# A change to a kernel

A Trainium2 kernel in raw Bass. Each change is traced through the code before it is run; then its result is given, and at the end why.

## The inputs

From the reference program:

~~~python
D_MODEL = 1024
BATCH = 1
SEQ = 256
DEPTH = 1
N_NSA_HEADS = 8
N_KV_HEADS = 2
GQA_GROUP = N_NSA_HEADS // N_KV_HEADS
HEAD_DIM = 64
NSA_WIDTH = N_NSA_HEADS * HEAD_DIM
KV_WIDTH = N_KV_HEADS * HEAD_DIM
N_BRANCHES = 3
N_GATES = N_BRANCHES * N_NSA_HEADS
CMP_BLOCK = 32
CMP_STRIDE = 16
CMP_HIDDEN = 4 * HEAD_DIM
SLC_BLOCK = 64
SLC_TOPK = 16
N_LOCAL_BLOCKS = 2
WINDOW = 512
Q_BLOCK = 128
GMLP_WIDTH = D_MODEL - NSA_WIDTH
N_GMLP_GROUPS = 8
GMLP_GROUP_DIM = GMLP_WIDTH // N_GMLP_GROUPS
GMLP_CHUNK = 128
IN_WIDTH = NSA_WIDTH + 6 * KV_WIDTH + N_GATES + 2 * GMLP_WIDTH
D_FF = ((8 * D_MODEL + 3 * 256 - 1) // (3 * 256)) * 256
N_BUCKETS = 32
REL_MAX_DISTANCE = 128
RMS_EPS = 1e-6
LN_EPS = 1e-5
gather_blocks = jax.vmap(jax.vmap(lambda blocks, ix: blocks[ix]))
CHUNK = 64
EPS = 1e-6
ATTN_HEADS = 16
Q_RANK = 256
KV_RANK = 128
IDX_HEADS = 16
IDX_DIM = 64
TOPK_MAX = 256
NUM_BUCKETS = 32
MAX_DISTANCE = 128
D_INNER = 2 * D_MODEL
SSD_HEADDIM = 64
SSD_GROUPS = 8
def setup_inputs(seed=0):
    out = dict(first_inputs(seed))
    for name, value in second_inputs(seed + 1).items():
        if name != "x":
            out[name + "_2"] = value
    return out
def setup_inputs(seed=0):
    import zlib
    import numpy as np
    out = dict(_drawn_inputs(seed))
    spreads = {}
    factors = {'cmp_pos_k': 8.0,
     'gmlp_ln_b': 6.46,
     'ada_b_2': 2.821,
     'pre_norm_mix_2': 3.737,
     'post_norm_mix_2': 6.491,
     'pre_norm_ffn_2': 4.632,
     'post_norm_ffn_2': 6.746,
     'q_norm_2': 8.0,
     'kv_norm_2': 8.0,
     'rel_bias_2': 7.071,
     'kidx_norm_2': 8.0,
     'conv_b_2': 8.0,
     'd_skip_2': 200.0,
     'ssd_norm_2': 6.615}
    for name, (base, spread) in spreads.items():
        noise = np.random.default_rng([zlib.crc32(name.encode()), seed]).standard_normal(out[name].shape)
        drawn = base * np.exp(spread * noise) if base else spread * noise
        out[name] = jnp.asarray(drawn.astype(out[name].dtype))
    for name, factor in factors.items():
        out[name] = (out[name] * factor).astype(out[name].dtype)
    return out
~~~

## The kernel

This version passes the check below. Parts that the changes do not touch are left out, as marked.

~~~python
from contextlib import ExitStack
import numpy as np
import concourse.bass as bass
from concourse import mybir
F32 = mybir.dt.float32
F32R = mybir.dt.float32r
BF16 = mybir.dt.bfloat16
I32 = mybir.dt.int32
ALU = mybir.AluOpType
ACT = mybir.ActivationFunctionType
AX = mybir.AxisListType
P = 128
S = 256
# ... lines 14 to 19 stand in the diff
KV1 = G1 * DH
NCMP, CSTRIDE, CBLOCK = 15, 16, 32
NCP = 16
# ... lines 23 to 34 left out
DI = 2048
KI = DI // P
# ... lines 37 to 39 left out
RING = 4
UNIT = 1024
AHEAD = 2
def shape_constants():
    r = np.arange(P)
    ident = np.eye(P, dtype=np.float32)
# ... lines 46 to 53 left out
    lo[16], hi[16] = 2.0e9, -2.0e9
    cols = np.zeros((P, 4), np.float32)
# ... lines 56 to 61 stand in the diff
        hot[max(b for b in range(32) if T5_FIRST[b] <= S - 1 - c), c] = 1.0
    return np.ascontiguousarray(mats, np.float32), hot
def at(i, per, const):
    return const if i is None else i * per + const
# ... lines 66 to 69 left out
def _emit(nc, ctx, a, out):
    def sem(name):
        return ctx.enter_context(nc.semaphore(name))
    def sb(name, shape, dt=F32, where=ctx):
        return where.enter_context(nc.sbuf_tensor(name, shape, dt))
    bank = [ctx.enter_context(nc.psum_tensor(f"bank{i}", [P, 512], F32)) for i in range(8)]
    bank3 = [b[:, :].rearrange("p (a n) -> p a n", a=2) for b in bank]
    w_raw = sb("w_raw", [P, RING, UNIT])
    w_hi = sb("w_hi", [P, RING, UNIT], F32R)
    w_lo = sb("w_lo", [P, RING, UNIT], F32R)
    h_hi = sb("h_hi", [P, KD, S], F32R)
    h_lo = sb("h_lo", [P, KD, S], F32R)
    ff_hi = sb("ff_hi", [P, KF, S], F32R)
    ff_lo = sb("ff_lo", [P, KF, S], F32R)
    xT = sb("xT", [P, KD, S])
    work = sb("work", [P, KD, S])
    mT = sb("mT", [P, KD, S])
# ... lines 87 to 97 stand in the diff
    p1 = ExitStack()
    x_tok = sb("x_tok", [P, TT, D], F32, p1)
    table1 = sb("table1", [32, H1], F32, p1)
    toep = sb("toep", [P, H1, TOEP], F32, p1)
    w_gates = sb("w_gates", [P, KD, 24], F32, p1)
# ... lines 103 to 122 left out
    hot = zu[:, :, :].rearrange("p t s -> p (t s)")[0:32, 0:2 * S]
    bias_row = wsT[:, :, :].rearrange("p g t -> p (g t)")[0:H1, 0:2 * S]
# ... lines 125 to 127 left out
    mix = x_tok[:, :, :].rearrange("p t d -> p (t d)").rearrange("p (k s) -> p k s", k=KD)
# ... lines 129 to 139 left out
    szT = sb("szT", [P, KI, S], F32, p2)
# ... lines 141 to 155 left out
    mT_flat = mT[:, :, :].rearrange("p k s -> p (k s)")
# ... lines 157 to 186 left out
    xsT = sb("xsT", [P, KI, S], F32, pb)
    x_dt = sb("x_dt", [P, TT, DI], F32, pb)
    bT = sb("bT", [P, NG, S], F32, pb)
    cT = sb("cT", [P, NG, S], F32, pb)
    cbm = var_sd[:, :, :].rearrange("p a s -> p (a s)")[:, 0:384]
    pb.close()
    p2.close()
# ... lines 194 to 201 stand in the diff
            self.n, self.ks, self.reader = n, ks, reader
            self.u0, self.b0 = Stream.units, Stream.blocks
            self.act0, self.dve0 = Stream.act_blocks, Stream.dve_blocks
# ... lines 205 to 208 left out
    s_kc = Stream(1, (4, 4), "dve")
    s_in = Stream(8, (4, 4), "act")
    s_cmp = Stream(2, (4, 4, 4, 4), "act")
    s_wo = Stream(4, (4, 4), "act")
    s_gu = Stream(22, (4, 4), "pair")
    s_dn = Stream(4, (4, 4, 4, 4, 4, 2), "act")
# ... lines 215 to 222 left out
    s_os = Stream(4, (4, 4, 4, 4), "dve")
    s_wo2 = Stream(4, (4, 4), "act")
    s_gu2 = Stream(22, (4, 4), "pair")
    s_dn2 = Stream(4, (4, 4, 4, 4, 4, 2), "act")
# ... lines 227 to 229 left out
    act_read, dve_read = sem("act_read"), sem("dve_read")
    act_own, dve_own, pool_own = sem("act_own"), sem("dve_own"), sem("pool_own")
    consts_in, rows_in, x_in, hot_in = sem("consts_in"), sem("rows_in"), sem("x_in"), sem("hot_in")
# ... lines 233 to 237 left out
                                             sem("ssd_in"), sem("uv_in"))
    out_done = sem("out_done")
# ... lines 240 to 247 stand in the diff
    tblk_hi_ready, tblk_lo_ready = sem("tblk_hi_ready"), sem("tblk_lo_ready")
    hid_ready, kcvc_mm, kcvc_ready = sem("hid_ready"), sem("kcvc_mm"), sem("kcvc_ready")
# ... lines 250 to 269 left out
    xs_T, xs_ready, cb_mm, cb_ready, ud_ready, seg_mm, dec_ready, m_mat, y_mm, y_ready = (
        sem("xs_T"), sem("xs_ready"), sem("cb_mm"), sem("cb_ready"), sem("ud_ready"),
        sem("seg_mm"), sem("dec_ready"), sem("m_mat"), sem("y_mm"), sem("y_ready"))
    y_gain, y_hi, y_lo, mix2_ready = sem("y_gain"), sem("y_hi"), sem("y_lo"), sem("mix2_ready")
    out_T, out_act, out_ready = sem("out_T"), sem("out_act"), sem("out_ready")
    C_MIX, C_MIXP, C_FFN, C_FFNP, C_MIX2, C_MIXP2, C_FFN2, C_FFNP2, C_C = (8 * i for i in range(9))
# ... lines 276 to 281 stand in the diff
        def v(name):
            x = a[name]
            return (x if len(x.shape) == 1 else x.rearrange("a n -> (a n)")).rearrange(
                "(t p) -> t p", p=P)
        for c, name in ((C_MIX, "norm_mix_pre"), (C_MIXP, "norm_mix_post"), (C_FFN, "norm_ffn_pre"),
                        (C_FFNP, "norm_ffn_post"), (C_MIX2, "pre_norm_mix_2"),
                        (C_MIXP2, "post_norm_mix_2"), (C_FFN2, "pre_norm_ffn_2"),
                        (C_FFNP2, "post_norm_ffn_2"), (C_C, "c_2"), (C_SSD, "ssd_norm_2"),
                        (C_CONVB, "conv_b_2"), (C_QN, "q_norm_2")):
            x = v(name)
            yield rows[c:c + x.shape[0], 0, :], x
        ki = a["kidx_norm_2"].rearrange("(a n) -> a n", a=1)
        yield rows[C_KI:C_KI + 1, 0, 0:64], ki
        yield rows[C_KI:C_KI + 1, 0, 64:128], ki
        yield rows[:, 1, :], a["conv_w_2"].rearrange("w (t p) -> (w t) p", p=P)
        yield rows[0:48, 2, :], v("ada_b_2")
        yield rows[POS_K:POS_K + 16, 2, :], a["cmp_pos_k"][0].rearrange("(t a) d -> t (a d)", a=2)
        yield rows[POS_V:POS_V + 16, 2, :], a["cmp_pos_v"][0].rearrange("(t a) d -> t (a d)", a=2)
    n_rows_dma = 18
    w_in, w_in2 = a["w_in"][0], a["w_in_2"]
    TILES1 = [(h, qt) for hp in range(H1 // 2) for qt in range(TT) for h in (2 * hp, 2 * hp + 1)]
# ... lines 303 to 309 stand in the diff
                sp.wait_ge(hi_ready, at(i, per, u - RING + 1))
                sp.wait_ge(lo_ready, at(i, per, u - RING + 1))
            sp.dma_start(dst, src.rearrange("(k p) c -> p k c", p=P)).then_inc(landed[u % RING], 16)
        def load_block(st, b, w, c0, i=None, per=0, ci=0, ncol=256):
# ... lines 314 to 351 left out
        load_stream(s_gb, w_in2, 7664)
        load_stream(s_os, a["w_o_ssd_2"], 0)
# ... lines 354 to 372 stand in the diff
                       ).then_inc(gates_in, 16)
        for n, name in enumerate(("cmp_w2_k", "cmp_w2_v")):
# ... lines 375 to 381 left out
        for t, name in ((ln_g, "gmlp_ln_g"), (ln_b, "gmlp_ln_b")):
            pool.dma_start(t[:, :], bass.AP(a[name].tensor, 0, [[0, P], [1, GW]])).then_inc(ln_in, 16)
        pool.wait_ge(bias_ready, 1)
        pool.dma_start(bias_dram, bias_row[:, :]).then_inc(bias_out, 16)
        pool.wait_ge(bias_out, 16)
        pool.wait_ge(x_T, 2)
# ... lines 388 to 394 stand in the diff
                if c or i is not None:
                    pool.wait_ge(ada_used, at(i, per, 8 * c + 2 * j - 6))
                pool.dma_start(ada_raw[:, j, :].rearrange("p (k c) -> p k c", k=2),
                               ada[:, 2 * j:2 * j + 2, bass.ds(at(i, 512, 512 * c), 512)]
                               ).then_inc(ada_in[j], 16)
# ... lines 400 to 406 stand in the diff
        pool.dma_start(pos_i[:, S:S + TT], a["positions_2"][0].rearrange("(t p) -> p t", p=P),
                       allow_slow_non_contiguous=True).then_inc(pos_in, 16)
# ... lines 409 to 411 left out
        pool.dma_start(dt_bias[:, :], bass.AP(a["dt_bias_2"].tensor, 0, [[0, P], [1, HS]])).then_inc(ssd_in, 16)
        pool.dma_start(a_row[:, :], bass.AP(a["a_log_2"].tensor, 0, [[0, P], [1, HS]])).then_inc(ssd_in, 16)
# ... lines 414 to 421 left out
        pool.affine_select(out=pick[:, :], in_=pick[:, :], pattern=[[1, 16 * P]], compare_op=ALU.is_ge,
                           fill=0.0, base=0, channel_multiplier=-16).then_inc(pool_own, 1)
        pool.wait_ge(pool_own, 2)
        pool.affine_select(out=pick[:, :], in_=pick[:, :], pattern=[[-1, 16 * P]], compare_op=ALU.is_ge,
                           fill=0.0, base=15, channel_multiplier=16).then_inc(pick_ready, 1)
# ... lines 427 to 434 left out
    def _(act):
        own, done_units = [0], [0]
        def link(ins):
            own[0] += 1
            ins.then_inc(act_own, 1)
            act.wait_ge(act_own, own[0])
        def split(i, per, u, n=UNIT):
            act.wait_ge(landed[u % RING], at(i, 4 * per, 16 * (u // RING + 1)))
            if u >= RING:
                act.wait_ge(unit_used, at(i, per, u - RING + 1))
            act.activation(w_hi[:, u % RING, 0:n], w_raw[:, u % RING, 0:n], ACT.Copy).then_inc(hi_ready, 1)
# ... lines 446 to 449 left out
        def before_block(st, b):
            end = st.u0 + (b + 1) * len(st.ks)
            split_to(end + AHEAD)
            act.wait_ge(unit_used, end)
        def loop_block(st, b, i, blocks_per_turn=2):
            n = len(st.ks)
            for j in range(n):
                split(i, n * blocks_per_turn, st.u0 + b * n + AHEAD + j)
# ... lines 458 to 481 stand in the diff
                act.wait_ge(dve_read, at(i, 1, st.dve0))
                act.activation(silu_g[:, :, :], bank3[st.b0 % 2], ACT.Silu).then_inc(act_read, 1)
                for j in range(2):
                    split(i, 4, st.u0 + 4 + j)
                act.wait_ge(dve_read, at(i, 1, st.dve0 + 1))
# ... lines 487 to 501 stand in the diff
            src = bank3[(s_in.b0 + b) % 2]
            for g in range(G1):
                for half in range(2):
                    act.activation(kdup[64 * half:64 * half + 64, g, br, :],
                                   src[64 * g:64 * g + 64, 0, :], ACT.Copy)
            act.activation(v_tok[:, :, br * KV1:(br + 1) * KV1],
                           src[:, 1, :].rearrange("p (t d) -> p t d", t=TT), ACT.Copy
                           ).then_inc(act_read, 1)
        read_kv(0, 0)
        for b in (1, 2):
            before_block(s_in, b)
            act.activation(qT[:, 2 * b - 2:2 * b, :], bank3[(s_in.b0 + b) % 2], ACT.Copy,
                           scale=DH ** -0.5).then_inc(act_read, 1)
        read_kv(3, 1)
        for b in (4, 5):
            before_block(s_in, b)
            act.activation(gv[:, :, 256 * (b - 4):256 * (b - 3)], bank3[(s_in.b0 + b) % 2],
                           ACT.Gelu_apprx_tanh).then_inc(act_read, 1)
        for b in (6, 7):
            before_block(s_in, b)
            act.activation(zu[:, 2 * (b - 6):2 * (b - 5), :], bank3[(s_in.b0 + b) % 2],
                           ACT.Gelu_apprx_tanh).then_inc(act_read, 1)
# ... lines 524 to 533 left out
        act.activation(ln_st[:, :, 2:3], ln_st[:, :, 1:2], ACT.Sqrt).then_inc(ln_sd, 1)
        act.wait_ge(kcvc_mm, 1)
        act.activation(kc_dup[:, :], bank[6][:, 0:2 * NCMP], ACT.Copy)
        act.activation(vc[:, :, :], bank[6][0:NCMP, 128:256].rearrange("p (g d) -> p g d", g=2),
                       ACT.Copy).then_inc(kcvc_ready, 1)
        for n in range(len(TILES1) + 1):
            if n < len(TILES1):
                nk = P * (TILES1[n][1] + 1)
                act.wait_ge(max_ready, n + 1)
                for br, (c0, cn) in enumerate(((0, NCMP), (NCP, nk), (NCP + S, nk))):
                    ins = act.activation(probs[:, n % 2, c0:c0 + cn], probs[:, n % 2, c0:c0 + cn], ACT.Exp,
                                         bias=st1[:, n % 2, 0, br:br + 1],
                                         accum_out=st1[:, n % 2, 1, br:br + 1])
                ins.then_inc(exp_ready, 1)
            if n >= 1:
                m = n - 1
                half, qt = TILES1[m][0] % 2, TILES1[m][1]
# ... lines 551 to 553 left out
                act.activation(pT[0:NCMP, m % 2, 0, :], bank[4 + half][0:NCMP, P:2 * P], ACT.Copy)
                act.activation(pT[:, m % 2, 1:3 + 2 * qt, :],
# ... lines 556 to 576 stand in the diff
                if b == 0:
                    act.activation(junk[:, t, :], bank3[s_lat.b0 % 2][:, t, :], ACT.Square,
                                   accum_out=st2[:, t, 0:1])
                else:
                    act.activation(junk[:, 2 + t, 0:CKV], bank3[(s_lat.b0 + 1) % 2][:, t, 0:CKV], ACT.Square,
# ... lines 582 to 586 left out
        act.activation(st2[:, :, 6:9], st2[:, :, 3:6], ACT.Sqrt).then_inc(lat_sd, 1)
        act.wait_ge(qn_ready, 1)
        act.activation(ff_hi[:, 0:2, :], rn[:, :, :], ACT.Copy).then_inc(qn_hi, 1)
        for b in range(s_uq.n):
            before_block(s_uq, b)
            act.activation(uq[:, :, 2 * b:2 * b + 2].rearrange("p q h -> p h q"),
                           bank3[(s_uq.b0 + b) % 2], ACT.Copy, scale=CKV ** -0.5).then_inc(act_read, 1)
        for b in range(s_qi.n):
            before_block(s_qi, b)
            act.activation(qi[:, 2 * b:2 * b + 2, :], bank3[(s_qi.b0 + b) % 2], ACT.Copy
                           ).then_inc(act_read, 1)
# ... lines 598 to 611 left out
        for n in range(NTILE + 1):
            if n < NTILE:
                act.wait_ge(lt_max, n + 1)
                act.activation(p2buf[:, n % 2, :], bank[2 + n % 2][:, 0:S], ACT.Exp,
                               bias=st3[:, n % 2, 0:1], accum_out=st3[:, n % 2, 1:2]).then_inc(lt_exp, 1)
            if n >= 1:
# ... lines 618 to 621 left out
                act.activation(p2T[:, m % 2, :, :],
                               bank[4 + m % 2][:, 0:S].rearrange("p (k r) -> p k r", k=2),
                               ACT.Copy).then_inc(lt_pT, 1)
        for b in range(4):
            act.wait_ge(uv_mm, b + 1)
            act.activation(ff_hi[:, 8 + 2 * b:10 + 2 * b, :], bank3[2 + b], ACT.Copy).then_inc(uv_hi, 1)
        with act.Fori(0, s_ga.n // 2) as i:
            for b in range(2):
                loop_block(s_ga, b, i)
                act.activation(mT[:, bass.ds(at(i, 4, 2 * b), 2), :], bank3[(s_ga.b0 + b) % 2],
                               ACT.Sigmoid).then_inc(act_read, 1)
# ... lines 633 to 637 left out
        link(act.activation(dt_sc[:, 1, :, :], dt_sc[:, 1, :, :], ACT.Ln, bias=1.0))
        act.activation(a_row[:, :], a_row[:, :], ACT.Exp).then_inc(dt_b, 1)
        for b in range(s_xbc.n):
            split_to(s_xbc.u0 + (b + 1) * 2 + AHEAD)
            act.wait_ge(dve_read, s_xbc.dve0 + b + 1)
# ... lines 643 to 656 stand in the diff
            for b in range(2):
                loop_block(s_gb, b, i)
                act.activation(work[:, bass.ds(at(i, 4, 2 * b), 2), :], bank3[(s_gb.b0 + b) % 2],
                               ACT.Sigmoid).then_inc(act_read, 1)
# ... lines 661 to 684 stand in the diff
        def link(ins):
            own[0] += 1
            ins.then_inc(dve_own, 1)
            dve.wait_ge(dve_own, own[0])
        def lo_of(dst, src, hi):
            return dve.tensor_tensor(dst, src, hi.bitcast(F32), ALU.subtract)
        def split(i, per, u):
            r = u % RING
            dve.wait_ge(hi_ready, at(i, per, u + 1))
            lo_of(w_lo[:, r, :], w_raw[:, r, :], w_hi[:, r, :]).then_inc(lo_ready, 1)
# ... lines 695 to 698 left out
        def before_block(st, b):
            end = st.u0 + (b + 1) * len(st.ks)
            split_to(end + AHEAD)
            dve.wait_ge(unit_used, end)
        def end_loop(st):
            done_units[0] = st.u0 + st.n * len(st.ks) + AHEAD
        def follow(st):
            n = 2 * len(st.ks)
            with dve.Fori(0, st.n // 2) as i:
# ... lines 708 to 737 stand in the diff
                    split(i, 4, st.u0 + 2 + j)
# ... lines 739 to 742 left out
                dve.wait_ge(unit_used, at(i, 4, st.u0 + 4))
                dve.wait_ge(act_read, at(i, 1, st.act0 + 1))
                dve.tensor_tensor(ffv[:, :, :], silu_g[:, :, :], bank3[(st.b0 + 1) % 2], ALU.mult
                                  ).then_inc(dve_read, 1)
                dve.wait_ge(ff_hi_ready, at(i, 1, ff0 + 1))
# ... lines 748 to 768 stand in the diff
                tok = bank3[s_kc.b0 % 2][64 * g:64 * g + 64, n, :].rearrange("p (j t a) -> p t j a", t=8, a=2)
                for par in range(2):
                    rows64 = slice(64 * par, 64 * par + 64)
# ... lines 772 to 780 left out
        lo_of(tblk_lo[:, :, :, :], tblk[:, :, :, :], tblk_hi[:, :, :, :]).then_inc(tblk_lo_ready, 1)
# ... lines 782 to 784 left out
        dve.wait_ge(act_read, s_in.act0 + 6)
# ... lines 786 to 821 left out
        for n in range(len(TILES1) + 3):
# ... lines 823 to 849 left out
            if n >= 6 and (n - 6) % 4 == 0:
# ... lines 851 to 863 stand in the diff
                src = ada_raw[:, k // 2, (k % 2) * 512:(k % 2 + 1) * 512]
                if k % 2 == 0:
                    dve.wait_ge(ada_in[k // 2], at(i, 16, 16 * (c + 1)))
                if k == 0:
                    ins = dve.tensor_scalar(acc, src, c_silu[:, 0:1], None, ALU.mult)
                else:
                    dve.wait_ge(ada_used, at(i, 8, 8 * c + k))
# ... lines 871 to 874 left out
        multiply_pairs(s_gu, 0, extra=lambda i: modulate(i, 8, 1))
        dve.wait_ge(ada_mm, 1)
        link(dve.tensor_tensor(mod[:, :], bank[6][:, 0:48], cols[:, 2, ADA_B:ADA_B + 48], ALU.add))
        for n, (m0, c0, plus) in enumerate(((8, C_MIX2, 1.0), (16, C_MIXP2, 0.0), (32, C_FFN2, 1.0),
                                            (40, C_FFNP2, 0.0))):
            ins = dve.scalar_tensor_tensor(gains[:, n, :], mod[:, m0:m0 + 8], plus, cols[:, 0, c0:c0 + 8],
# ... lines 881 to 891 stand in the diff
        link(dve.tensor_copy(last_f[:, :], last_i[:, :]))
        link(dve.tensor_scalar(last_f[:, :], last_f[:, :], 64.0, None, ALU.add))
# ... lines 894 to 913 left out
        for n, count in enumerate((QR, CKV, 64)):
# ... lines 915 to 1011 left out
        for b in range(s_xbc.n):
            before_block(s_xbc, b)
            src = bank3[(s_xbc.b0 + b) % 2]
            dst = (xsT[:, 2 * b:2 * b + 2, :] if b < 8 else bT[:, 2 * b - 16:2 * b - 14, :] if b < 12
# ... lines 1016 to 1040 left out
        for h in range(HS + 2):
# ... lines 1042 to 1053 left out
            if h >= 3 and h % 2 == 1:
                i = (h - 3) // 2
                dve.wait_ge(y_mm, 2 * i + 2)
# ... lines 1057 to 1067 stand in the diff
        for b in range(s_os.n):
            before_block(s_os, b)
            if b == 0:
                dve.wait_ge(act_read, s_gb.act0 + s_gb.n)
            part = work[:, 2 * b:2 * b + 2, :]
            dve.tensor_tensor(part, bank3[(s_os.b0 + b) % 2], part, ALU.mult).then_inc(dve_read, 1)
            dve.wait_ge(dve_read, s_os.dve0 + b + 1)
# ... lines 1075 to 1094 stand in the diff
            b = st.b0 + n
            if i is None and n >= 2 or i is not None:
                for s, e0 in ((act_read, st.act0), (dve_read, st.dve0)):
                    if (st.reader == "act") == (s is act_read) and st.reader != "pair":
                        pe.wait_ge(s, at(i, 2, e0 + n - 1))
                if st.reader == "pair":
                    if n % 2 == 0:
                        pe.wait_ge(act_read, at(i, 1, st.act0 + n // 2))
                    else:
                        pe.wait_ge(dve_read, at(i, 1, st.dve0 + n // 2))
        def enter(st):
            if st.act0:
# ... lines 1107 to 1113 stand in the diff
            for nk in st.ks:
                pe.wait_ge(lo_ready, at(i, per, u + 1))
                hi = w_hi[:, u % RING, 0:nk * 256].rearrange("p (k c) -> p k c", k=nk)
# ... lines 1117 to 1122 stand in the diff
                            ins = pe.matmul(out_b[:, s, :], w[:, kk, c], x[:, k, :], start=first,
                                            stop=end and last and s == 1, skip_group_check=True)
                            first = False
                    k += 1
                ins.then_inc(unit_used, 1)
                u += 1
        def tm_block(st, n, x_hi, x_lo, ncol=256):
# ... lines 1130 to 1147 left out
        def kv_block(st, n):
# ... lines 1149 to 1151 left out
            for j in range(2):
# ... lines 1153 to 1156 left out
                for kk in range(4):
# ... lines 1158 to 1162 left out
                    for t in range(TT):
                        c = slice(t * P, t * P + P)
                        for w, x, last in ((hi, h_hi, False), (hi, h_lo, False), (lo, h_hi, True)):
# ... lines 1166 to 1201 stand in the diff
        fm_block(s_in, 2, h_hi, h_lo)
        kv_block(s_in, 3)
        tm_block(s_in, 4, h_hi, h_lo)
        tm_block(s_in, 5, h_hi, h_lo)
# ... lines 1206 to 1245 left out
        for half in range(2):
# ... lines 1247 to 1266 left out
        for n in range(len(TILES1) + 2):
            if n < len(TILES1):
                h, qt = TILES1[n]
                half, g, nk = h % 2, h // 4, P * (qt + 1)
# ... lines 1271 to 1279 left out
            if 1 <= n <= len(TILES1):
# ... lines 1281 to 1286 left out
                for br in range(2):
                    for kt in range(qt + 1):
                        c0 = (br * (qt + 1) + kt) * P
                        k0 = NCP + br * S + kt * P
                        ins = pe.transpose(bank[6][:, c0:c0 + P], probs[:, m % 2, k0:k0 + P], ident)
                ins.then_inc(pT_mm, 1)
            if n >= 2:
                m = n - 2
                h, qt = TILES1[m]
                half, g, hp = h % 2, h // 4, m // 4
# ... lines 1297 to 1301 left out
                for br in range(2):
                    for kt in range(qt + 1):
                        ins = pe.matmul(o, v_tok[:, kt, br * KV1 + 64 * g:br * KV1 + 64 * g + 64],
# ... lines 1305 to 1316 stand in the diff
                            start=True, stop=True)
        ins.then_inc(ada_mm, 1)
        pe.wait_ge(ff_lo_ready, 11)
# ... lines 1320 to 1326 stand in the diff
        pe.wait_ge(ssd_in, 80)
        for t in range(TT):
            for k in range(KD):
                ins = pe.matmul(bank[6][:, HS * t:HS * t + HS], work[:, k, t * P:(t + 1) * P],
# ... lines 1331 to 1349 left out
        for r in range(8):
# ... lines 1351 to 1353 left out
            for j in range(4):
                half, h = j // 2, 4 * r4 + 2 * (j % 2) + j // 2
# ... lines 1356 to 1396 left out
        for h in range(H2):
            half = h % 2
# ... lines 1399 to 1405 left out
        fm_stream(s_oa, ff_hi, ff_lo, k0=8)
# ... lines 1407 to 1419 left out
        for h in range(HS + 1):
# ... lines 1421 to 1438 left out
            if h >= 1:
                m = h - 1
                i, half = m // 2, m % 2
                pe.wait_ge(m_mat, m + 1)
                if half == 0 and i >= 2:
                    pe.wait_ge(y_ready, i - 1)
                r64 = slice(64 * half, 64 * half + 64)
                pe.matmul(bank[4 + i % 2][r64, 0:S], x_dt[:, 0, 64 * m:64 * m + 64], m_buf[:, m % 2, 0:S],
# ... lines 1447 to 1473 stand in the diff
    nc = bacc.Bacc("TRN2", target_bir_lowering=False, num_devices=1)
    mats, hot = shape_constants()
    arrays = {name: np.ascontiguousarray(x) for name, x in inputs.items()}
    arrays["shape_mats"], arrays["shape_hot"] = mats, hot
# ... lines 1478 to 1483 left out
~~~

## The check

Each version is built for the chip and then run in the instruction-level simulator with its race detector on. The run must end, and the outputs must be finite and agree with the reference within bounds. A version can fail by a data race, a semaphore race, a deadlock, NaN or inf, wrong values, a read of memory that it has not written, or a refusal by the build. The simulator fills memory that was never written with NaN and refuses most reads of bytes that still belong to an earlier tile.

## Change 1, to the kernel above

~~~diff
--- before.py
+++ after.py
@@ -14,6 +14,9 @@
 TT = S // P
 D = 1024
 KD = D // P
+CT = 2
+NCH = KD // CT
+RMS_EPS = 1.0e-6
 NEG = -1.0e30
 NEG_TAKEN = -3.0e38
 H1, G1, DH = 8, 2, 64
@@ -56,6 +59,7 @@
     cols[:, 0] = np.tile(lo, 4)
     cols[:, 1] = np.tile(hi, 4)
     cols[:, 2] = r >= CBLOCK - 1
+    cols[:, 3] = RMS_EPS
     mats = np.concatenate([ident, upper, tri, ones, tri, ident[::-1], cols], axis=1)
     hot = np.zeros((32, 2 * S), np.float32)
     for c in range(S):
@@ -87,11 +91,12 @@
     mats = sb("mats", [P, 6 * P + 4])
     ident, upper, tri, ones = (mats[:, i * P:(i + 1) * P] for i in range(4))
     tri_ones, tri_ones_tri, flip = mats[:, 2 * P:4 * P], mats[:, 2 * P:5 * P], mats[:, 5 * P:6 * P]
-    range_lo, range_hi, has_block = (mats[:, 6 * P + i:6 * P + i + 1] for i in range(3))
+    range_lo, range_hi, has_block, eps = (mats[:, 6 * P + i:6 * P + i + 1] for i in range(4))
     cols = sb("cols", [P, 3, P])
     rstd = sb("rstd", [P, S])
     var_sd = sb("var_sd", [P, 2, S])
-    var, sd = var_sd[:, 0, :], var_sd[:, 1, :]
+    sd = var_sd[:, 1, :]
+    warm = sb("warm", [P, 16])
     mod = sb("mod", [P, 48])
     gains = sb("gains", [P, 4, KD])
     c_silu = sb("c_silu", [P, KD])
@@ -194,8 +199,7 @@
     ud = work_flat[:, 0:512].rearrange("p (b t s) -> p b t s", b=2, t=2)
     decay = work_flat[:, 512:1280].rearrange("p (b n) -> p b n", b=2)
     m_buf = work_flat[:, 1280:2048].rearrange("p (b n) -> p b n", b=2)
-    out_tok = mT_flat.rearrange("p (t d) -> p t d", t=TT)
-    ysq = x_dt[:, :, :].rearrange("p t d -> p (t d)").rearrange("p (k s) -> p k s", k=KI)
+    out_tok = w_raw[:, 0:TT, :]
     class Stream:
         units, blocks, act_blocks, dve_blocks = 0, 0, 0, 0
         def __init__(self, n, ks, reader):
@@ -240,8 +244,7 @@
     rows_T, cols_ready, x_T, x_act, x_dve = (sem("rows_T"), sem("cols_ready"), sem("x_T"),
                                              sem("x_act"), sem("x_dve"))
     bias_mm, bias_ready = sem("bias_mm"), sem("bias_ready")
-    sq_ready, ss_ready, var_ready, sd_ready = (sem("sq_ready"), sem("ss_ready"), sem("var_ready"),
-                                               sem("sd_ready"))
+    sq_ready, ss_ready, sd_ready = sem("sq_ready"), sem("ss_ready"), sem("sd_ready")
     h_ready, h_hi_ready, h_lo_ready = sem("h_ready"), sem("h_hi_ready"), sem("h_lo_ready")
     x_ready = sem("x_ready")
     gate_mm, gates_act, gates_ready = sem("gate_mm"), sem("gates_act"), sem("gates_ready")
@@ -276,6 +279,9 @@
     C_SSD, C_CONVB, C_QN, C_KI = 72, 88, 120, 122
     R_USED = (123, 128, 80)
     ADA_B, POS_K, POS_V = 0, 48, 64
+    SQ0 = (None, 0, 4, 8, 12, 16, 20, 28, 32, 36)
+    def chunk(c):
+        return slice(CT * c, CT * c + CT)
     def col(tile, c):
         return cols[:, tile, c:c + 1]
     def fill_rows():
@@ -303,7 +309,10 @@
     block = ctx.enter_context(nc.Block())
     @block.sync
     def _(sp):
-        sp.dma_start(x_tok[:, :, :], a["x"][0].rearrange("(t p) d -> p t d", p=P)).then_inc(x_in, 16)
+        for t in range(TT):
+            sp.dma_start(x_tok[:, t, :], a["x"][0, t * P:(t + 1) * P, :]).then_inc(x_in, 16)
+        for dst, src in list(fill_rows())[::2]:
+            sp.dma_start(dst, src).then_inc(rows_in, 16)
         def load(i, per, u, src, nk, ncol, part=None):
             dst = w_raw[:, u % RING, 0:nk * ncol].rearrange("p (k c) -> p k c", k=nk)
             if u >= RING:
@@ -354,19 +363,14 @@
         load_stream(s_wo2, a["w_out_2"], 0)
         load_pairs(s_gu2, a["w_ffn_in_2"], FF)
         load_stream(s_dn2, a["w_ffn_out_2"], 0)
-        for t in range(TT):
-            sp.wait_ge(out_act, t + 1)
-            sp.wait_ge(out_ready, t + 1)
-            sp.dma_start(out[0, t * P:(t + 1) * P, :], out_tok[:, t, :]).then_inc(out_done, 16)
-        sp.wait_ge(out_done, 16 * TT)
+        for half, ready in ((0, out_act), (1, out_ready)):
+            for t in range(TT):
+                sp.wait_ge(ready, t + 1)
+                c = slice(512 * half, 512 * half + 512)
+                sp.dma_start(out[0, t * P:(t + 1) * P, c], out_tok[:, t, c]).then_inc(out_done, 16)
+        sp.wait_ge(out_done, 2 * 16 * TT)
     @block.gpsimd
     def _(pool):
-        pool.dma_start(mats[:, :], a["shape_mats"]).then_inc(consts_in, 16)
-        n = 0
-        for dst, src in fill_rows():
-            pool.dma_start(dst, src).then_inc(rows_in, 16)
-            n += 1
-        assert n == n_rows_dma
         pool.dma_start(hot[:, :], a["shape_hot"]).then_inc(hot_in, 16)
         pool.dma_start(table1[:, :], a["rel_bias"]).then_inc(hot_in, 16)
         pool.dma_start(w_gates[:, :, :], w_in[:, 1280:1304].rearrange("(k p) c -> p k c", p=P)
@@ -388,7 +392,7 @@
         for h0, h1, dst in ((0, 5, hankel_a), (5, H1, hankel_b)):
             pool.dma_start(dst, bass.AP(bias_dram.tensor, h0 * 2 * S, [[1, P], [2 * S, h1 - h0], [1, TOEP]])
                            ).then_inc(toep_in, 16)
-        pool.wait_ge(x_ready, 1)
+        pool.wait_ge(x_ready, NCH)
         ada = a["ada_w_2"].rearrange("(k p) c -> p k c", p=P)
         def load_ada(i, per, c):
             for j in range(4):
@@ -400,7 +404,7 @@
         load_ada(None, 0, 0)
         with pool.Fori(0, 11) as i:
             load_ada(i, 8, 1)
-        pool.wait_ge(x_ready, 2)
+        pool.wait_ge(x_ready, 2 * NCH)
         pool.wait_ge(mod_ready, 1)
         pool.dma_start(kv_gain[:, :], bass.AP(a["kv_norm_2"].tensor, 0, [[0, P], [1, CKV]])).then_inc(lat_in, 16)
         pool.dma_start(pos_i[:, 0:S], bass.AP(a["positions_2"].tensor, 0, [[0, P], [1, S]])).then_inc(pos_in, 16)
@@ -458,24 +462,23 @@
             act.wait_ge(unit_used, at(i, n * blocks_per_turn, st.u0 + (b + 1) * n))
         def end_loop(st):
             done_units[0] = st.u0 + st.n * len(st.ks) + AHEAD
-        def square(n, ready, value, src):
-            act.wait_ge(ready, value)
-            act.activation(work[:, :, :], src, ACT.Square).then_inc(sq_ready, 1)
-        def root(n):
-            act.wait_ge(var_ready, n)
-            act.activation(sd, var, ACT.Sqrt).then_inc(sd_ready, 1)
-        def operand_hi(n):
-            act.wait_ge(h_ready, n)
-            act.activation(h_hi[:, :, :], work[:, :, :], ACT.Copy).then_inc(h_hi_ready, 1)
+        def square_x(m):
+            for c in range(NCH):
+                act.wait_ge(x_ready, NCH * (m - 1) + c + 1)
+                act.activation(work[:, chunk(c), :], xT[:, chunk(c), :], ACT.Square).then_inc(sq_ready, 1)
+        def root(n, count=D):
+            act.activation(warm[:, n:n + 1], eps, ACT.Sqrt)
+            act.wait_ge(ss_ready, n)
+            act.activation(sd, bank[7][:, 0:S], ACT.Sqrt, bias=eps, scale=1.0 / count).then_inc(sd_ready, 1)
+        def operand_hi(n, src, ready, base):
+            for c in range(NCH):
+                act.wait_ge(ready, base + c + 1)
+                act.activation(h_hi[:, chunk(c), :], src[:, chunk(c), :], ACT.Copy).then_inc(h_hi_ready, 1)
         def read_m(st):
-            with act.Fori(0, st.n // 2) as i:
-                for b in range(2):
-                    loop_block(st, b, i)
-                    ins = act.activation(mT[:, bass.ds(at(i, 4, 2 * b), 2), :],
-                                         bank3[(st.b0 + b) % 2], ACT.Copy)
-                    ins.then_inc(act_read, 1)
-            end_loop(st)
-            act.wait_ge(act_read, st.act0 + st.n)
+            for b in range(st.n):
+                before_block(st, b)
+                act.activation(work[:, chunk(b), :], bank3[(st.b0 + b) % 2], ACT.Square).then_inc(sq_ready, 1)
+                act.activation(mT[:, chunk(b), :], bank3[(st.b0 + b) % 2], ACT.Copy).then_inc(act_read, 1)
         def read_pairs(st):
             with act.Fori(0, st.n // 2) as i:
                 loop_block(st, 0, i)
@@ -487,15 +490,19 @@
                 act.activation(ff_hi[:, bass.ds(at(i, 2, 0), 2), :], ffv[:, :, :], ACT.Copy
                                ).then_inc(ff_hi_ready, 1)
             end_loop(st)
-        act.wait_ge(x_T, 1)
+        act.dma_start(mats[:, :], a["shape_mats"]).then_inc(consts_in, 16)
+        for dst, src in list(fill_rows())[1::2]:
+            act.dma_start(dst, src).then_inc(rows_in, 16)
         for j in (0, 1):
-            ins = act.activation(xT[:, 2 * j:2 * j + 2, :], bank3[2 + j], ACT.Copy)
-        ins.then_inc(x_act, 1)
-        act.wait_ge(x_act, 1)
-        square(1, x_dve, 1, xT[:, :, :])
+            act.wait_ge(x_T, j + 1)
+            act.activation(xT[:, chunk(j), :], bank3[2 + j], ACT.Copy)
+            act.activation(work[:, chunk(j), :], bank3[2 + j], ACT.Square).then_inc(sq_ready, 1)
+        for j in (2, 3):
+            act.wait_ge(x_dve, j - 1)
+            act.activation(work[:, chunk(j), :], xT[:, chunk(j), :], ACT.Square).then_inc(sq_ready, 1)
+        root(1)
         split_to(AHEAD)
-        root(1)
-        operand_hi(1)
+        operand_hi(1, work, h_ready, 0)
         split_to(s_kc.u0 + 2 + AHEAD)
         def read_kv(b, br):
             before_block(s_in, b)
@@ -556,21 +563,20 @@
                                bank[6][:, 0:2 * (qt + 1) * P].rearrange("p (k q) -> p k q", q=P),
                                ACT.Copy).then_inc(pT_ready, 1)
         act.wait_ge(att_ready, H1 // 2)
-        act.activation(h_hi[:, :, :], mix[:, :, :], ACT.Copy).then_inc(h_hi_ready, 1)
+        for c in range(NCH):
+            act.activation(h_hi[:, chunk(c), :], mix[:, chunk(c), :], ACT.Copy).then_inc(h_hi_ready, 1)
         read_m(s_wo)
-        square(2, act_read, s_wo.act0 + s_wo.n, mT[:, :, :])
         root(2)
-        square(3, x_ready, 1, xT[:, :, :])
+        square_x(1)
         root(3)
         act.activation(c_silu[:, :], cols[:, 0, C_C:C_C + KD], ACT.Silu).then_inc(c_ready, 1)
-        operand_hi(2)
+        operand_hi(3, work, h_ready, NCH)
         read_pairs(s_gu)
         read_m(s_dn)
-        square(4, act_read, s_dn.act0 + s_dn.n, mT[:, :, :])
         root(4)
-        square(5, x_ready, 2, xT[:, :, :])
+        square_x(2)
         root(5)
-        operand_hi(3)
+        operand_hi(4, work, h_ready, 2 * NCH)
         for b in range(2):
             before_block(s_lat, b)
             for t in range(TT):
@@ -643,14 +649,21 @@
             dst = (xsT[:, 2 * b:2 * b + 2, :] if b < 8 else bT[:, 2 * b - 16:2 * b - 14, :] if b < 12
                    else cT[:, 2 * b - 24:2 * b - 22, :])
             act.activation(dst, dst, ACT.Silu).then_inc(xbc_ready, 1)
+        def square_y(i):
+            act.wait_ge(y_ready, i + 1)
+            ins = act.activation(xsT[:, i, :], szT[:, i, :], ACT.Square)
+            if i % CT == CT - 1:
+                ins.then_inc(sq_ready, 1)
         for h in range(HS):
             act.wait_ge(seg_mm, h + 1)
             if h >= 2:
                 act.wait_ge(m_mat, h - 1)
             act.activation(decay[:, h % 2, :], bank[2 + h % 2][:, 0:384], ACT.Exp).then_inc(dec_ready, 1)
-        act.wait_ge(y_ready, KI)
-        act.activation(ysq, szT[:, :, :], ACT.Square).then_inc(sq_ready, 1)
-        root(6)
+            if h >= 4 and h % 2 == 0:
+                square_y((h - 4) // 2)
+        square_y(KI - 2)
+        square_y(KI - 1)
+        root(6, DI)
         act.wait_ge(y_gain, 1)
         act.activation(ff_hi[:, 0:KI, :], szT[:, :, :], ACT.Copy).then_inc(y_hi, 1)
         with act.Fori(0, s_gb.n // 2) as i:
@@ -661,24 +674,18 @@
         end_loop(s_gb)
         for b in range(s_os.n):
             split_to(s_os.u0 + (b + 1) * 4 + AHEAD)
-        act.wait_ge(mix2_ready, s_os.n)
-        act.activation(h_hi[:, :, :], mT[:, :, :], ACT.Copy).then_inc(h_hi_ready, 1)
+        operand_hi(5, mT, mix2_ready, 0)
         read_m(s_wo2)
-        square(7, act_read, s_wo2.act0 + s_wo2.n, mT[:, :, :])
         root(7)
-        square(8, x_ready, 3, xT[:, :, :])
+        square_x(3)
         root(8)
-        operand_hi(4)
+        operand_hi(6, work, h_ready, 3 * NCH)
         read_pairs(s_gu2)
-        for b in range(s_dn2.n):
-            before_block(s_dn2, b)
-            act.activation(mT[:, 2 * b:2 * b + 2, :], bank3[(s_dn2.b0 + b) % 2], ACT.Copy
-                           ).then_inc(act_read, 1)
-        square(9, act_read, s_dn2.act0 + s_dn2.n, mT[:, :, :])
+        read_m(s_dn2)
         root(9)
-        for j in range(2):
-            act.wait_ge(out_T, 2 * j + 1)
-            act.activation(out_tok[:, j, 0:512], bank[2 + 2 * j][:, :], ACT.Copy).then_inc(out_act, 1)
+        act.wait_ge(out_T, 1)
+        for t in range(TT):
+            act.activation(out_tok[:, t, 0:512], bank[2 + 2 * t][:, :], ACT.Copy).then_inc(out_act, 1)
     @block.vector
     def _(dve):
         own, done_units = [0], [0]
@@ -708,30 +715,33 @@
                 for j in range(n):
                     split(i, n, st.u0 + AHEAD + j)
             end_loop(st)
-        def variance(n, count=D):
-            dve.wait_ge(ss_ready, n)
-            dve.tensor_scalar(var, bank[7][:, 0:S], 1.0 / count, 1e-6, ALU.mult, ALU.add
-                              ).then_inc(var_ready, 1)
+        def rstd_of(n):
             dve.wait_ge(sd_ready, n)
             link(dve.reciprocal(rstd[:, :], sd))
-        def pre_norm(gain, shift=None):
-            for k in range(KD):
-                ins = dve.scalar_tensor_tensor(work[:, k, :], xT[:, k, :], gain(k), rstd[:, :],
+        def normed(c, src, gain):
+            for k in range(CT * c, CT * c + CT):
+                ins = dve.scalar_tensor_tensor(work[:, k, :], src[:, k, :], gain(k), rstd[:, :],
                                                ALU.mult, ALU.mult)
-            if shift is not None:
-                link(ins)
-                for k in range(KD):
-                    ins = dve.tensor_scalar(work[:, k, :], work[:, k, :], shift(k), None, ALU.add)
-            ins.then_inc(h_ready, 1)
-        def operand_lo(n, src):
-            dve.wait_ge(h_hi_ready, n)
-            lo_of(h_lo[:, :, :], src, h_hi[:, :, :]).then_inc(h_lo_ready, 1)
+            return ins
+        def operand_lo(c, n, src):
+            dve.wait_ge(h_hi_ready, NCH * (n - 1) + c + 1)
+            lo_of(h_lo[:, chunk(c), :], src[:, chunk(c), :], h_hi[:, chunk(c), :]).then_inc(h_lo_ready, 1)
+        def pre_norm(n, gain, shift=None):
+            for c in range(NCH + 1):
+                if c < NCH:
+                    ins = normed(c, xT, gain)
+                    if shift is not None:
+                        link(ins)
+                        for k in range(CT * c, CT * c + CT):
+                            ins = dve.tensor_scalar(work[:, k, :], work[:, k, :], shift(k), None, ALU.add)
+                    ins.then_inc(h_ready, 1)
+                if c >= 1:
+                    operand_lo(c - 1, n, work)
         def post_norm(gain):
-            for k in range(KD):
-                ins = dve.scalar_tensor_tensor(work[:, k, :], mT[:, k, :], gain(k), rstd[:, :],
-                                               ALU.mult, ALU.mult)
-            link(ins)
-            dve.tensor_tensor(xT[:, :, :], xT[:, :, :], work[:, :, :], ALU.add).then_inc(x_ready, 1)
+            for c in range(NCH):
+                link(normed(c, mT, gain))
+                dve.tensor_tensor(xT[:, chunk(c), :], xT[:, chunk(c), :], work[:, chunk(c), :], ALU.add
+                                  ).then_inc(x_ready, 1)
         def multiply_pairs(st, ff0, extra=None):
             with dve.Fori(0, st.n // 2) as i:
                 for j in range(2):
@@ -748,21 +758,19 @@
                 lo_of(ff_lo[:, bass.ds(at(i, 2, 0), 2), :], ffv[:, :, :],
                       ff_hi[:, bass.ds(at(i, 2, 0), 2), :]).then_inc(ff_lo_ready, 1)
             end_loop(st)
+        for j in (2, 3):
+            dve.wait_ge(x_T, j + 1)
+            dve.tensor_copy(xT[:, chunk(j), :], bank3[2 + j]).then_inc(x_dve, 1)
         dve.wait_ge(bias_mm, 1)
-        dve.tensor_copy(bias_row[:, 0:S], bank[7][0:H1, 0:S])
+        dve.tensor_copy(bias_row[:, 0:S], bank[1][0:H1, 0:S])
         dve.memset(bias_row[:, S:2 * S], NEG).then_inc(bias_ready, 1)
         dve.wait_ge(rows_T, 1)
         for t in range(3):
             ins = dve.tensor_copy(cols[:, t, 0:R_USED[t]], bank[6][:, t * P:t * P + R_USED[t]])
         link(ins)
-        dve.wait_ge(x_T, 2)
-        for j in (2, 3):
-            ins = dve.tensor_copy(xT[:, 2 * j:2 * j + 2, :], bank3[2 + j])
-        ins.then_inc(x_dve, 1)
         split_to(AHEAD)
-        variance(1)
-        pre_norm(lambda k: col(0, C_MIX + k))
-        operand_lo(1, work[:, :, :])
+        rstd_of(1)
+        pre_norm(1, lambda k: col(0, C_MIX + k))
         before_block(s_kc, 0)
         for n, pos in ((0, POS_K), (1, POS_V)):
             for g in range(G1):
@@ -851,13 +859,13 @@
                 hp = (n - 6) // 4
                 dve.wait_ge(pv_mm, 4 * hp + 4)
                 dve.tensor_copy(mix[:, hp, :], bank3[7][:, hp % 2, :]).then_inc(att_ready, 1)
-        operand_lo(2, mix[:, :, :])
+        for c in range(NCH):
+            operand_lo(c, 2, mix)
         follow(s_wo)
-        variance(2)
+        rstd_of(2)
         post_norm(lambda k: col(0, C_MIXP + k))
-        variance(3)
-        pre_norm(lambda k: col(0, C_FFN + k))
-        operand_lo(3, work[:, :, :])
+        rstd_of(3)
+        pre_norm(3, lambda k: col(0, C_FFN + k))
         def modulate(i, per, c):
             acc = ada_acc[:, bass.ds(at(i, 512, 512 * c), 512)]
             for k in range(KD):
@@ -881,11 +889,10 @@
                                            ALU.add, ALU.mult)
         ins.then_inc(mod_ready, 1)
         follow(s_dn)
-        variance(4)
+        rstd_of(4)
         post_norm(lambda k: col(0, C_FFNP + k))
-        variance(5)
-        pre_norm(lambda k: gains[:, 0, k:k + 1], lambda k: mod[:, k:k + 1])
-        operand_lo(4, work[:, :, :])
+        rstd_of(5)
+        pre_norm(4, lambda k: gains[:, 0, k:k + 1], lambda k: mod[:, k:k + 1])
         dve.wait_ge(pos_in, 32)
         dve.tensor_copy(pos_f[:, :], pos_i[:, :])
         link(dve.tensor_scalar(last_i[:, :], pos_i[:, S:S + TT], -64, None, ALU.bitwise_and))
@@ -1057,11 +1064,11 @@
                 link(dve.scalar_tensor_tensor(xsT[:, i, :], xsT[:, i, :], skip[:, i:i + 1],
                                               bank[4 + i % 2][:, 0:S], ALU.mult, ALU.add))
                 dve.tensor_tensor(szT[:, i, :], szT[:, i, :], xsT[:, i, :], ALU.mult).then_inc(y_ready, 1)
-        dve.wait_ge(sq_ready, 6)
+        dve.wait_ge(sq_ready, SQ0[6] + KI // CT)
         for k in range(KI):
             ins = dve.tensor_scalar(szT[:, k, :], szT[:, k, :], col(0, C_SSD + k), None, ALU.mult)
         ins.then_inc(y_gain, 1)
-        variance(6, DI)
+        rstd_of(6)
         dve.wait_ge(y_hi, 1)
         lo_of(ff_lo[:, 0:KI, :], szT[:, :, :], ff_hi[:, 0:KI, :]).then_inc(y_lo, 1)
         follow(s_gb)
@@ -1075,20 +1082,20 @@
             link(dve.tensor_tensor(part, part, rstd[:, :].unsqueeze(1).broadcast_to([P, 2, S]), ALU.mult))
             dve.tensor_tensor(mT[:, 2 * b:2 * b + 2, :], mT[:, 2 * b:2 * b + 2, :], part, ALU.add
                               ).then_inc(mix2_ready, 1)
-        operand_lo(5, mT[:, :, :])
+        for c in range(NCH):
+            operand_lo(c, 5, mT)
         follow(s_wo2)
-        variance(7)
+        rstd_of(7)
         post_norm(lambda k: gains[:, 1, k:k + 1])
-        variance(8)
-        pre_norm(lambda k: gains[:, 2, k:k + 1], lambda k: mod[:, 24 + k:25 + k])
-        operand_lo(6, work[:, :, :])
+        rstd_of(8)
+        pre_norm(6, lambda k: gains[:, 2, k:k + 1], lambda k: mod[:, 24 + k:25 + k])
         multiply_pairs(s_gu2, 11)
         split_to(n_units)
-        variance(9)
+        rstd_of(9)
         post_norm(lambda k: gains[:, 3, k:k + 1])
-        for j in range(2):
-            dve.wait_ge(out_T, 2 * j + 2)
-            dve.tensor_copy(out_tok[:, j, 512:1024], bank[3 + 2 * j][:, :]).then_inc(out_ready, 1)
+        dve.wait_ge(out_T, 2)
+        for t in range(TT):
+            dve.tensor_copy(out_tok[:, t, 512:1024], bank[3 + 2 * t][:, :]).then_inc(out_ready, 1)
     @block.tensor
     def _(pe):
         def free_bank(st, n, i=None):
@@ -1107,7 +1114,7 @@
                 pe.wait_ge(act_read, st.act0)
             if st.dve0:
                 pe.wait_ge(dve_read, st.dve0)
-        def fm_block(st, n, x_hi, x_lo, i=None, turn=2, k0=0):
+        def fm_block(st, n, x_hi, x_lo, i=None, turn=2, k0=0, lo0=None):
             free_bank(st, n, i)
             out_b = bank3[(st.b0 + n) % 2]
             u, k, first, per = st.u0 + n * len(st.ks), k0, True, turn * len(st.ks)
@@ -1117,6 +1124,8 @@
                 lo = w_lo[:, u % RING, 0:nk * 256].rearrange("p (k c) -> p k c", k=nk)
                 for kk in range(nk):
                     end = kk == nk - 1 and u == st.u0 + (n + 1) * len(st.ks) - 1
+                    if lo0 is not None and k % CT == 0:
+                        pe.wait_ge(h_lo_ready, lo0 + k // CT + 1)
                     for s in range(2):
                         c = slice(s * P, s * P + P)
                         for w, x, last in ((hi, x_hi, False), (hi, x_lo, False), (lo, x_hi, True)):
@@ -1166,36 +1175,38 @@
                             ins = pe.matmul(out_b[:, 1, c], x[:, k, c], w[:, kk, P:2 * P], start=False,
                                             stop=k == KD - 1 and t == 1 and last, skip_group_check=True)
                 ins.then_inc(unit_used, 1)
-        def fm_stream(st, x_hi, x_lo, k0=0):
+        def fm_stream(st, x_hi, x_lo, k0=0, lo0=None):
             enter(st)
-            with pe.Fori(0, st.n // 2) as i:
+            if lo0 is not None:
+                fm_block(st, 0, x_hi, x_lo, lo0=lo0)
+                fm_block(st, 1, x_hi, x_lo)
+            with pe.Fori(0 if lo0 is None else 1, st.n // 2) as i:
                 for n in range(2):
                     fm_block(st, n, x_hi, x_lo, i, 2, k0)
         def sum_squares(n, sq, tiles=KD):
-            pe.wait_ge(sq_ready, n)
             for k in range(tiles):
+                if k % CT == 0:
+                    pe.wait_ge(sq_ready, SQ0[n] + k // CT + 1)
                 ins = pe.matmul(bank[7][:, 0:S], ones, sq[:, k, :], start=k == 0, stop=k == tiles - 1)
             ins.then_inc(ss_ready, 1)
         pe.wait_ge(consts_in, 16)
-        pe.wait_ge(hot_in, 32)
-        pe.matmul(bank[7][0:H1, :], table1[:, :], hot[:, :], start=True, stop=True).then_inc(bias_mm, 1)
+        pe.wait_ge(x_in, 16 * TT)
+        for j in range(4):
+            for k in (0, 1):
+                for t in range(TT):
+                    ins = pe.transpose(bank[2 + j][:, k * S + t * P:k * S + (t + 1) * P],
+                                       x_tok[:, t, (2 * j + k) * P:(2 * j + k + 1) * P], ident)
+            ins.then_inc(x_T, 1)
         pe.wait_ge(rows_in, 16 * n_rows_dma)
         for t in range(3):
             ins = pe.transpose(bank[6][:, t * P:t * P + R_USED[t]], rows[0:R_USED[t], t, :],
                                ident[0:R_USED[t], 0:R_USED[t]])
         ins.then_inc(rows_T, 1)
-        pe.wait_ge(x_in, 16)
-        for j in range(4):
-            for k in (0, 1):
-                for t in range(TT):
-                    ins = pe.transpose(bank[2 + j][:, k * S + t * P:k * S + (t + 1) * P],
-                                       x_tok[:, t, (2 * j + k) * P:(2 * j + k + 1) * P], ident)
-            if j % 2:
-                ins.then_inc(x_T, 1)
+        sum_squares(1, work)
+        pe.wait_ge(hot_in, 32)
+        pe.matmul(bank[1][0:H1, :], table1[:, :], hot[:, :], start=True, stop=True).then_inc(bias_mm, 1)
+        fm_block(s_kc, 0, h_hi, h_lo, lo0=0)
         pe.wait_ge(bias_ready, 1)
-        sum_squares(1, work)
-        pe.wait_ge(h_lo_ready, 1)
-        fm_block(s_kc, 0, h_hi, h_lo)
         kv_block(s_in, 0)
         pe.wait_ge(dve_read, 1)
         fm_block(s_in, 1, h_hi, h_lo)
@@ -1305,12 +1316,10 @@
                                         pT[:, m % 2, 1 + br * (qt + 1) + kt, :], start=False,
                                         stop=br == 1 and kt == qt)
                 ins.then_inc(pv_mm, 1)
-        pe.wait_ge(h_lo_ready, 2)
-        fm_stream(s_wo, h_hi, h_lo)
+        fm_stream(s_wo, h_hi, h_lo, lo0=NCH)
         sum_squares(2, work)
         sum_squares(3, work)
-        pe.wait_ge(h_lo_ready, 3)
-        fm_stream(s_gu, h_hi, h_lo)
+        fm_stream(s_gu, h_hi, h_lo, lo0=2 * NCH)
         pe.wait_ge(ada_used, 8 * 12)
         for c in range(48):
             ins = pe.matmul(bank[6][:, c:c + 1], ada_acc[:, c * P:(c + 1) * P], ones[:, 0:1],
@@ -1320,7 +1329,7 @@
         fm_stream(s_dn, ff_hi, ff_lo)
         sum_squares(4, work)
         sum_squares(5, work)
-        pe.wait_ge(h_lo_ready, 4)
+        pe.wait_ge(h_lo_ready, 4 * NCH)
         enter(s_lat)
         tm_block(s_lat, 0, h_hi, h_lo)
         tm_block(s_lat, 1, h_hi, h_lo, ncol=208)
@@ -1447,27 +1456,26 @@
                           start=True, stop=False)
                 pe.matmul(bank[4 + i % 2][r64, P:S], x_dt[:, 1, 64 * m:64 * m + 64],
                           m_buf[:, m % 2, S:S + P], start=False, stop=True).then_inc(y_mm, 1)
-        sum_squares(6, ysq, KI)
+        sum_squares(6, xsT, KI)
         fm_stream(s_gb, h_hi, h_lo)
         pe.wait_ge(y_lo, 1)
         enter(s_os)
         fm_stream(s_os, ff_hi, ff_lo)
-        pe.wait_ge(h_lo_ready, 5)
-        fm_stream(s_wo2, h_hi, h_lo)
+        fm_stream(s_wo2, h_hi, h_lo, lo0=4 * NCH)
         sum_squares(7, work)
         sum_squares(8, work)
-        pe.wait_ge(h_lo_ready, 6)
-        fm_stream(s_gu2, h_hi, h_lo)
+        fm_stream(s_gu2, h_hi, h_lo, lo0=5 * NCH)
         pe.wait_ge(ff_lo_ready, 22)
         fm_stream(s_dn2, ff_hi, ff_lo)
         sum_squares(9, work)
-        pe.wait_ge(x_ready, 4)
-        for t in range(TT):
-            for k in range(KD):
+        for k in range(KD):
+            if k % CT == 0:
+                pe.wait_ge(x_ready, 3 * NCH + k // CT + 1)
+            for t in range(TT):
                 ins = pe.transpose(bank[2 + 2 * t + k // 4][:, (k % 4) * P:(k % 4 + 1) * P],
                                    xT[:, k, t * P:(t + 1) * P], ident)
-                if k % 4 == 3:
-                    ins.then_inc(out_T, 1)
+            if k % 4 == 3:
+                ins.then_inc(out_T, 1)
 def kernel(**inputs):
     import concourse.bacc as bacc
     from concourse.bass_utils import run_bass_kernel_spmd
~~~

### Trace

1. Hunks in order.
- Constants: `CT = 2`, `NCH = 4`, `RMS_EPS`; `cols[:, 3]` is filled and `eps` names that column; `warm` is new, `var` goes.
- `out_tok` moves from mT to `w_raw[:, 0:TT, :]`; `ysq` goes; `var_ready` goes; `SQ0` and `chunk` are new.
- SP: x in two DMAs, half the row fills, four output stores. Pool loses mats and row fills; `x_ready` waits become 4 and 8.
- ACT: mats and the other row fills, chunked squares, `root` reading bank 7, static `read_m`, `square_y` into xsT.
- DVE: `rstd_of`, chunked norms, reordered start.
- PE: `lo0`, static first two blocks, chunked `sum_squares`, x transposes first, bias matmul in bank 1, new output order.

2. Is `eps` written before its use? `cols = np.zeros((P, 4))` has column 3 and mats is `6 * P + 4` wide, so the slice is in bounds. ACT issues the DMA but has no `consts_in` wait. Its first `root(1)` stands after `act.wait_ge(x_T, j + 1)`, and PE raises x_T only after `pe.wait_ge(consts_in, 16)`. That closes it. The bias is a [P,1] pointer operand and the input is PSUM, both legal for ScalarE. `warm[:, n:n+1]` reaches n = 9 of 16, and nothing reads it.

3. Row fills: 12 named, 2 ki, 1 conv, 1 ada, 2 pos, so 18; `[::2]` and `[1::2]` give 9 and 9. PE waits 288, the full total, so no partial meeting counts. x_in: two DMAs, wait 32, again the total.

4. x_T now rises four times. ACT waits 1, 2; DVE waits 3, 4; x_dve reaches 2, and ACT waits `j - 1` = 1, 2. Yet Pool keeps `pool.wait_ge(x_T, 2)`, formerly the end of all x transposes and now only half. Can its Hankel DMA overwrite x_tok bytes still being transposed? The destinations are defined in lines left out. Pool first waits `bias_ready`, which DVE raises after `bias_mm`. PE now issues the bias matmul after all sixteen transposes and `sum_squares(1)`; the Trainium skill's TensorE page states that MATMULs start and complete in program order. So the stale count is harmless: `bias_mm` implies x_T 4.

5. Bank 1 for the bias. s_kc has b0 = 0, s_in b0 = 1, so `fm_block(s_kc, 0)` uses bank 0 and `kv_block(s_in, 0)` bank 1. Between them stands `pe.wait_ge(bias_ready, 1)`, raised after DVE's copy out of bank 1. No collision.

6. Start-up cycle? PE waits sq_ready 1 to 4; ACT's chunks 2 and 3 need x_dve, which DVE gives before its `bias_mm` wait. ACT then waits ss_ready, does `split_to(AHEAD)`, and DVE's split follows. PE meanwhile needs hot_in, then lo_ready and h_lo. SP's row DMAs have no wait. No cycle. ACT now writes work and xT before PE's row transposes; where rows lives is left out, so an alias there cannot be examined.

7. Counts of sq_ready: 4, 4, 4, 4, 4, 8, 4, 4, 4 for n = 1 to 9, starts 0, 4, 8, 12, 16, 20, 28, 32, 36, equal to `SQ0`. h_ready: norms 1, 3, 4, 6 have bases 0, 4, 8, 12, matching `operand_hi`. h_hi_ready takes six groups; `operand_lo` waits `NCH * (n - 1) + c + 1` with n = 1 to 6. PE's lo0 values 0, 4, 8, wait 16, then 16, 20 agree. x_ready: four post norms, 16; `square_x(1..3)` wait up to 4, 8, 12, and PE at the end 13 to 16.

8. `read_m` writes work while the stream runs. For s_wo, `before_block` waits unit_used of block 0, which needs all four h_lo chunks, so DVE is past its last read of mix and work. DVE then only splits. For s_wo2 the same chain passes `operand_lo(c, 5, mT)`, after the last s_os use of work and mT. mT is read in `post_norm` after `sd_ready`; the Sqrt stands behind the Copy on ACT's strict FIFO queue, and its increment fires on completion. Removing `act.wait_ge(act_read, ...)` is sound since Square now reads the bank.

9. Does post_norm chunk work race with square_x? DVE raises x_ready after the add that read chunk c; ACT overwrites only chunk c then. PE's earlier sum over work ended before ss_ready, which precedes sd_ready. Same-engine reads are linked, and `operand_lo` comes back through h_hi_ready. Bank 7: the next sum starts after a square that ACT issues behind its own `root`. sd: DVE's reciprocal precedes the x_ready that leads to the next root.

10. `fm_stream` with lo0: blocks 0 and 1 static, loop from i = 1. First loop trip, s_wo, n = 0: `at(i, 2, e0 + n - 1)` gives e0 + 1, block 0 read; lo_ready is 4 + u0 + 1, the fifth unit. For s_gu the pair waits give act0 + 1 and dve0 + 1; last trip i = 10 gives act0 + 10. Block 0's two units were split as AHEAD, so PE's lo_ready wait before h_lo cannot hang. Static ACT splits reach u0 + 8 + 2, where the next loop starts.

11. `square_y(i)` overwrites xsT[i] after y_ready i + 1, and DVE raises that after its last read of xsT[i]. At h = 4 ACT waits for y_ready 1, DVE's trip 3, needing y_mm 2 and so heads 0 and 1, whose exps are past. At h = 30, i = 13 needs trip 29 and heads to 27. DVE lines 1042 to 1053 are left out, but trip h - 1 can use exps up to h, already issued. Then 14 and 15: eight increments, 20 to 28. DVE waits 28 before changing szT. cbm overlaps sd, but root(6) follows ss_ready 6, behind every m_mat wait of PE.

12. Output: DVE's `split_to(n_units)` reads w_raw before post_norm 9, hence before x_ready 13 and out_T; ACT's splits precede too. So slots 0 and 1 are free. After k = 3 banks 2 and 4 hold both halves at out_T 1; after k = 7 banks 3 and 5 at 2. SP waits each half and then 64.

13. operand_hi(5) overwrites h_hi at mix2_ready 1. PE's s_gb ended before s_os block 0, so its reads are done.

14. No fault followed. The riskiest access is Pool's Hankel load behind the stale `x_T, 2`, closed by the bias matmul now standing after the transposes, with `pool.wait_ge(bias_ready, 1)`. The unseen place of rows remains a doubt. The forecast is a pass.

Verdict before the run: it passes the check (chance of passing: 83 in 100).

### Result

The version passed the check.

## Why change 1 passed

A near version failed with a data race:

~~~text
RaceCondition: Single-core race (core 0)
WRITE(mT) without proper synchronization with prior op READ(mT) which is DVE instruction #1366, but this WRITE is only synchronized with DVE instructions through #1365.
Prior Instruction I-4820 : DVE TensorScalarPtr out=[dt.float32@work_set+1024:[[2048, 128], [1, 256]]] in=[dt.float32@mT_set+1024:[[2048, 128], [1, 256]], dt.float32@gains_set+28:[[32, 128], [1, 1]], dt.float32@rstd_set:[[256, 128], [1, 256]]] op0=AluOpType.mult reverse0=False op1=AluOpType.mult reverse1=False apply_transpose=False is_tensor_scalar_addr=False is_scalar_tensor_tensor=True is_tensor_tensor_scan=False negate_second_output=False 
[cut]
~~~

From that version to this one:

~~~diff
--- before.py
+++ after.py
@@ -200,5 +200,5 @@
     decay = work_flat[:, 512:1280].rearrange("p (b n) -> p b n", b=2)
     m_buf = work_flat[:, 1280:2048].rearrange("p (b n) -> p b n", b=2)
-    out_tok = mT_flat.rearrange("p (t d) -> p t d", t=TT)
+    out_tok = w_raw[:, 0:TT, :]
     class Stream:
         units, blocks, act_blocks, dve_blocks = 0, 0, 0, 0
~~~

The easiest place to break was the output staging. PE now transposes as `post_norm` finishes each chunk: `pe.wait_ge(x_ready, 3 * NCH + k // CT + 1)` has asked only for 14, at k = 2, when `out_T` rises after k = 3. ACT may then write `out_tok[:, t, 0:512]` while DVE still normalises chunks 2 and 3 from mT.

In the near version `out_tok` was mT. With 256 columns per k, t = 1 covers mT columns 1024 to 1535, k = 4 and 5. The message's unordered read is `mT_set+1024` with `gains_set+28`, which is row 3, k = 4: the first read after chunk 1's add. The cut message does not name the writer, but the only printed writes to mT after that norm begins are those to `out_tok`, and only ACT's t = 1 copy covers k = 4.

`out_tok = w_raw[:, 0:TT, :]` removes the overlap. DVE's last w_raw reads, `split_to(n_units)`, precede `rstd_of(9)` and so every x_ready increment behind out_T. Each DVE split waits on `hi_ready`, so ACT's reads are finished too.

Before the change, `pe.wait_ge(x_ready, 4)` followed the whole add, so staging in mT was safe. The deciding rule comes from the code and the message: a wait on a partial count protects only the work before that increment.

The trace in hindsight. Step 12 decided it: `split_to(n_units)` frees w_raw before out_T. It did not ask why the buffer had moved from mT, and the last step ranked Pool's `x_T, 2` as the riskiest place instead of the staging. Step 11 rested partly on left-out DVE lines, and step 6 left the placement of rows open; the pass settles both for the checker only, and no run on the chip is shown.

To carry over. When a whole-tensor wait is split into chunk counts, check that every buffer written after an early count has no reader still working on later chunks, or, as here, stage in a buffer whose last reads stand ahead of that count.
